# A change to a kernel

A Trainium2 kernel in Tile for eight cores. Each change is traced through the code before it is run; then its result is given, and at the end why.

## The inputs

From the reference program:

~~~python
D_MODEL = 1024
BATCH = 1
SEQ = 512
DEPTH = 2
CHUNK = 64
Q_BLOCK = 128
N_MIXERS = 3
D_FF = 2816
EPS = 1e-6
A_HEADS = 8
A_KV_HEADS = 2
A_GROUP = A_HEADS // A_KV_HEADS
A_HEAD_DIM = 128
IDX_HEADS = 8
IDX_DIM = 64
TOPK_MAX = 256
A_SIZES = (A_HEADS * A_HEAD_DIM, A_KV_HEADS * A_HEAD_DIM, A_KV_HEADS * A_HEAD_DIM, IDX_HEADS * IDX_DIM, IDX_DIM, IDX_HEADS)
B_HEADS = 8
B_HEAD_DIM = 128
B_SIZES = (B_HEADS * B_HEAD_DIM, B_HEADS * B_HEAD_DIM, B_HEADS * B_HEAD_DIM, B_HEADS, B_HEADS * B_HEAD_DIM)
C_HEADS = 4
C_KEY_DIM = D_MODEL // 2
C_VAL_DIM = D_MODEL
C_HK = C_KEY_DIM // C_HEADS
C_HV = C_VAL_DIM // C_HEADS
C_GATE_RANK = 16
C_GATE_TAU = 16.0
C_SIZES = (C_KEY_DIM, C_KEY_DIM, C_VAL_DIM, C_VAL_DIM, C_GATE_RANK)
N_A = len(range(0, DEPTH, N_MIXERS))
N_B = len(range(1, DEPTH, N_MIXERS))
N_C = len(range(2, DEPTH, N_MIXERS))
kernel_name = "hybrid_dsa_fox_gla_macaron_adaln"
_drawn_inputs = setup_float32
def setup_float32(seed: int = 0) -> dict:
    key = jax.random.key(0)
    ks = jax.random.split(key, 24)
    nrm = lambda k, shape, s: jax.random.normal(k, shape, jnp.float32) * s
    D = D_MODEL
    return {
        "x": nrm(ks[0], (BATCH, SEQ, D), 1.0),
        "c": nrm(ks[1], (BATCH, D), 1.0),
        "mod_w": nrm(ks[2], (DEPTH, D, 9 * D), 0.5 * D ** -0.5),
        "mod_b": nrm(ks[3], (DEPTH, 9 * D), 0.02),
        "ffn1_w_gu": nrm(ks[4], (DEPTH, D, 2 * D_FF), D ** -0.5),
        "ffn1_w_down": nrm(ks[5], (DEPTH, D_FF, D), D_FF ** -0.5),
        "ffn2_w_gu": nrm(ks[6], (DEPTH, D, 2 * D_FF), D ** -0.5),
        "ffn2_w_down": nrm(ks[7], (DEPTH, D_FF, D), D_FF ** -0.5),
        "post_gain": 1.0 + nrm(ks[8], (DEPTH, D), 0.02),
        "dsa_w_in": nrm(ks[9], (N_A, D, sum(A_SIZES)), D ** -0.5),
        "dsa_q_gain": 1.0 + nrm(ks[10], (N_A, A_HEAD_DIM), 0.02),
        "dsa_k_gain": 1.0 + nrm(ks[11], (N_A, A_HEAD_DIM), 0.02),
        "dsa_w_out": nrm(ks[12], (N_A, A_HEADS * A_HEAD_DIM, D), (A_HEADS * A_HEAD_DIM) ** -0.5),
        "fox_w_in": nrm(ks[13], (N_B, D, sum(B_SIZES)), D ** -0.5),
        "fox_f_bias": jax.random.uniform(ks[14], (N_B, B_HEADS), jnp.float32, 1.0, 4.0),
        "fox_q_gain": 1.0 + nrm(ks[15], (N_B, B_HEAD_DIM), 0.02),
        "fox_k_gain": 1.0 + nrm(ks[16], (N_B, B_HEAD_DIM), 0.02),
        "fox_w_out": nrm(ks[17], (N_B, B_HEADS * B_HEAD_DIM, D), (B_HEADS * B_HEAD_DIM) ** -0.5),
        "gla_w_in": nrm(ks[18], (N_C, D, sum(C_SIZES)), D ** -0.5),
        "gla_w_gate_up": nrm(ks[19], (N_C, C_GATE_RANK, C_KEY_DIM), C_GATE_RANK ** -0.5),
        "gla_b_gate": nrm(ks[20], (N_C, C_KEY_DIM), 0.1),
        "gla_o_gain": 1.0 + nrm(ks[21], (N_C, C_HV), 0.02),
        "gla_w_out": nrm(ks[22], (N_C, C_VAL_DIM, D), C_VAL_DIM ** -0.5),
    }
def setup_float32(seed=0):
    import zlib
    import numpy as np
    out = dict(_drawn_inputs(seed))
    spreads = {}
    factors = {'dsa_q_gain': 8.0, 'dsa_k_gain': 8.0, 'fox_q_gain': 21.596, 'fox_k_gain': 8.0}
    for name, (base, spread) in spreads.items():
        noise = np.random.default_rng([zlib.crc32(name.encode()), seed]).standard_normal(out[name].shape)
        drawn = base * np.exp(spread * noise) if base else spread * noise
        out[name] = __import__('jax').numpy.asarray(drawn.astype(out[name].dtype))
    for name, factor in factors.items():
        out[name] = (out[name] * factor).astype(out[name].dtype)
    return out
def setup_inputs():
    return {k: jnp.asarray(v).astype(jnp.bfloat16) for k, v in setup_float32(0).items()}
~~~

## The kernel

This version passes the check below. Parts that the changes do not touch are left out, as marked.

~~~python
import numpy as np
import ml_dtypes
import concourse.bass as bass
from concourse import mybir
AX = ("core_a", "core_b", "hbm")
RG = [list(range(8))]
F32 = mybir.dt.float32
F16 = mybir.dt.float16
BF = mybir.dt.bfloat16
ACT = mybir.ActivationFunctionType
ALU = mybir.AluOpType
AXX = mybir.AxisListType.X
EPS = 1e-6
NEG = -1e30
L_A2A = 2.8
L_AG = 2.5
L_KK = 2.0
HOP = 0.13
FILL = 0.6
def input_shard_spec():
    return {
        "ffn1_w_down": (None, AX, None),
        "ffn2_w_down": (None, AX, None),
    }
def tile_of(x):
    return x.tensor.name if hasattr(x, "tensor") else None
def size_of(ap):
    m = 1
    for d in ap.shape[1:]:
        m *= d
    return m
class Clocked:
    log = []
    def __init__(self, engine, kind):
        self.engine, self.kind = engine, kind
    def __getattr__(self, name):
        f = getattr(self.engine, name)
        def call(out, *args, **kw):
# ... lines 39 to 53 left out
            r = [x for x in map(tile_of, args + tuple(v for k, v in kw.items() if k != "accum_out")) if x]
            Clocked.log.append((self.kind, t, w, r))
            return f(out, *args, **kw)
        return call
class At:
    def __init__(self, t):
        self.t = t
POLL = object()
BULK = object()
def kernel(tc, ins, outs):
    nc = tc.nc
# ... lines 65 to 87 left out
    same = (row[:, None] == row[None, :]).astype(np.float32)
# ... lines 89 to 93 left out
    with tc.sbuf_pool(name="wt", bufs=1) as wt, \
# ... lines 95 to 97 left out
        epsc = st.tile([128, 1], F32, name="epsc")
        nc.vector.memset(epsc[:], EPS)
        rows = st.tile([32, 128], BF, name="rows")
        nc.vector.memset(rows[:], 0.0)
        nc.scalar.dma_start(out=rows[0:8, :], in_=ins["c"][0].rearrange("(k p) -> k p", p=128))
        ident_b = st.tile([128, 128], BF, name="ident_b")
# ... lines 104 to 107 left out
        xr = wt.tile([64, 1024], BF, name="xr", tag="wo1")
        chain = []
        def load(dst, src, free=False, **kw):
            d = nc.sync.dma_start(out=dst, in_=src, **kw)
            if not free:
                if len(chain) >= 2:
                    tc.add_manual_dep(d.ins, chain[-2].ins.name,
                                      mybir.DependencyInfo(mybir.DependencyClass.Sync, mybir.DependencyReason.DATA),
                                      reason="bounded loads in flight")
                chain.append(d)
        mod_groups = [(0, 0, 3), (0, 24, 6), (1, 0, 9)]
        mod_t, mod_b = [], []
        def mod_load(gi):
            layer, t0, T = mod_groups[gi]
            t = wt.tile([128, 8, T * 128], BF, name=f"modw{gi}", tag=("sh8", "sh12", "sh18")[gi])
            src = ins["mod_w"][layer].rearrange("(k p) f -> p k f", p=128)
            n = (1, 4, 8)[gi]
            for i in range(n):
                ks = slice(8 // n * i, 8 // n * (i + 1))
                load(t[:, ks], src[:, ks, bass.ds(pid * (T * 128) + t0 * 128, T * 128)], free=gi == 0)
            b = st.tile([1, T * 128], BF, name=f"modb{gi}")
            load(b[:], ins["mod_b"][layer:layer + 1, bass.ds(pid * (T * 128) + t0 * 128, T * 128)], free=gi == 0)
            mod_t.append(t)
            mod_b.append(b)
        ffn_w = {}
        def ffn_load(layer, which):
            g = wt.tile([128, 8, 352], BF, name=f"wg{layer}{which}", tag="wg", bufs=2)
            u = wt.tile([128, 8, 352], BF, name=f"wu{layer}{which}", tag="wu", bufs=2)
            d = wt.tile([128, 3, 1024], BF, name=f"wd{layer}{which}", tag="wd", bufs=2)
            src = ins[f"ffn{which}_w_gu"][layer].rearrange("(k p) f -> p k f", p=128)
            for t, o in ((g, 0), (u, 2816)):
                for k in (0, 4):
                    load(t[:, k:k + 4], src[:, k:k + 4, bass.ds(pid * 352 + o, 352)])
            sd = ins[f"ffn{which}_w_down"][layer]
            load(d[:, 0:2, :], sd[0:256, :].rearrange("(k p) d -> p k d", p=128))
            load(d[:96, 2, :], sd[256:352, :])
            ffn_w[(layer, which)] = (g, u, d)
# ... lines 145 to 149 left out
        widx = wt.tile([128, 8, 584], BF, name="widx")
        wiw = st.tile([128, 8, 8], BF, name="wiw")
        for i in range(2):
            load(widx[:, 4 * i:4 * i + 4], din[:, 4 * i:4 * i + 4, 1536:2120])
        wdup = wt.tile([128, 8, 9, 2, 64], BF, name="wdup", tag="sh18")
        mod_load(1)
        am_b = st.tile([128, 2, 128], BF, name="am_b")
        load(am_b[:], c_am[bass.ds(pid * 128, 128), :].rearrange("p (h n) -> p h n", h=2))
        fc_f = st.tile([128, 292], F32, name="fc_f")
        load(fc_f[:], c_fc[:, :])
        ii_f = fc_f[:, 0:32]
        wqkv = wt.tile([128, 3, 8, 128], BF, name="wqkv", tag="sh8")
# ... lines 162 to 165 left out
        ee_b = st.tile([128, 4, 224], BF, name="ee_b")
        load(ee_b[:], c_ee[:, :].rearrange("p (q n) -> p q n", q=4))
        wo0 = wt.tile([128, 1, 1024], BF, name="wo0")
# ... lines 169 to 171 left out
        ident = st.tile([128, 128], F16, name="ident")
        nc.vector.tensor_copy(ident[:], ident_b[:])
        ones_d = st.tile([128, 128], BF, name="ones_d")
        nc.vector.memset(ones_d[:], 1.0 / 1024)
        ones_h = st.tile([128, 128], BF, name="ones_h")
        nc.vector.memset(ones_h[:], 1.0 / 128)
        ones_64 = st.tile([128, 128], F16, name="ones_64")
        nc.vector.memset(ones_64[:], 1.0 / 64)
        one2 = st.tile([1, 2], F16, name="one2")
        nc.vector.memset(one2[:], 0.0)
        nc.vector.memset(one2[:, 0:1], 1.0)
        one1 = st.tile([1, 1], F32, name="one1")
        nc.vector.memset(one1[:], 1.0)
        PB = {"a": 2, "b": 2}
        cur = [0]
        written, used, freed, rings = {}, {}, {}, {}
        def ring(t, tag, bufs):
            q = rings.setdefault(tag, [])
            name = tile_of(t[:])
            if len(q) >= bufs:
                freed[name] = used.get(q[-bufs], 0.0) + HOP
            q.append(name)
            return t
        def pt(shape, dt=F32, tag="a"):
            t = tag if tag == "b" else tag + str(cur[0])
            return ring(ps.tile(shape, dt, name="ps_" + t, tag=t, bufs=PB[tag]), t, PB[tag])
        oacc = ps.tile([128, 2, 256], F32, name="oacc", bufs=1)
        idle = ps.tile([128, 512], F32, name="idle", bufs=1)
        zeros = st.tile([128, 512], BF, name="zeros")
        nc.vector.memset(zeros[:], 0.0)
        PE, DV, AC = Clocked(nc.tensor, "pe"), Clocked(nc.vector, "dve"), Clocked(nc.scalar, "act")
        def own(shape, dt, name, bufs=1):
            return ring(wk.tile(shape, dt, name=name + str(cur[0]), bufs=bufs), name + str(cur[0]), bufs)
        tri_b = cm_b = wf = wff = fb = wo1 = None
        def late_loads_fn():
            nonlocal tri_b, cm_b, wf, wff, fb, wo1
            tri_b = st.tile([128, 384], BF, name="tri_b")
            load(tri_b[:], c_tri[:, :])
            cm_b = st.tile([128, 128], BF, name="cm_b")
            load(cm_b[:], c_cm[:, :])
            fin = ins["fox_w_in"][0].rearrange("(k p) f -> p k f", p=128)
            wf = wt.tile([128, 4, 8, 128], BF, name="wf", tag="sh8")
            for i, o in enumerate((2048, 1024, 0, 3080)):
                load(wf[:, i], fin[:, :, bass.ds(pid * 128 + o, 128)])
            wff = st.tile([128, 8], BF, name="wff")
            load(wff[:].unsqueeze(2), fin[:, :, bass.ds(pid + 3072, 1)], allow_slow_non_contiguous=True)
            fb = st.tile([128, 1], BF, name="fb")
            load(fb[:], ins["fox_f_bias"][0:1, bass.ds(pid, 1)].to_broadcast([128, 1]))
            wo1 = wt.tile([128, 1, 1024], BF, name="wo1", tag="wo1")
            load(wo1[:, 0], ins["fox_w_out"][0][bass.ds(pid * 128, 128), :])
            ffn_load(1, 2)
        cps = pt([128, 8], BF, "b")
        PE.transpose(cps[:], rows[0:8], ident_b[0:8, 0:8])
        ccol = st.tile([128, 8], F32, name="ccol")
        DV.tensor_copy(ccol[:], cps[:])
        condf = st.tile([128, 8], F32, name="condf")
# ... lines 228 to 232 left out
        cond = st.tile([128, 8, 2], F16, name="cond")
        DV.tensor_copy(cond[:, :, 0], condf[:])
        DV.tensor_tensor(cond[:, :, 1], condf[:], cond[:, :, 0], ALU.subtract)
        xs = [st.tile([128, 8, 32], F32, name=f"xs{h}") for h in range(2)]
# ... lines 237 to 239 left out
        for h in range(2):
            DV.tensor_copy(xs[h][:], xps[:, :, 32 * h:32 * h + 32])
        def allgather(dst, src, stream=None):
            with tc.collective(replica_groups=RG, shared_outs=[dst], sems=1, stream=stream) as cc:
                n = cc.remote_dma_broadcast_einops(dst, src, remote_sem=cc.sems[0], repeat="R p f -> S p R f")
                cc.wait_inc(cc.sems[0], n, acquire=[dst])
        def alltoall(dst, src, stream=None):
            with tc.collective(replica_groups=RG, shared_outs=[dst], sems=1, stream=stream) as cc:
                n = cc.remote_dma_broadcast_einops(dst, src, remote_sem=cc.sems[0], rearrange="R p S f -> S p R f")
                cc.wait_inc(cc.sems[0], n, acquire=[dst])
        mods = [[st.tile([128, 8], F32, name=f"mods{l}{j}") for j in range(9)] for l in range(2)]
        def mod_compute(gi):
            layer, t0, T = mod_groups[gi]
            p = pt([128, T, 2], F32, "b")
            for t in range(T):
                for k in range(8):
                    PE.matmul(p[:, t, :], mod_t[gi][:, k, 128 * t:128 * t + 128], cond[:, k, :],
                                     start=(k == 0), stop=False)
                PE.matmul(p[:, t, :], mod_b[gi][:, 128 * t:128 * t + 128], one2[:], start=False, stop=True)
            yield 0.0
            psb = wk.tile([128, T, 2], F32, name="modsb")
            DV.tensor_copy(psb[:], p[:])
            o = wk.tile([128, T], F32, name=f"modo{gi}", bufs=1)
            DV.tensor_tensor(o[:], psb[:, :, 0], psb[:, :, 1], ALU.add)
            g = st.tile([128, 8, T], F32, name=f"modg{gi}")
            allgather(g[:], o[:], "m")
            return g
        def mod_finish(gi, g):
            layer, t0, T = mod_groups[gi]
            gf = g[:].rearrange("p r t -> p (r t)")
            for j in range(t0 // 8, (t0 + 8 * T) // 8):
                s = gf[:, 8 * j - t0:8 * j - t0 + 8]
                m = mods[layer][j]
                if j in (1, 4, 7):
                    DV.tensor_scalar(m[:], s, 1.0, None, ALU.add)
                elif j in (2, 8):
                    DV.tensor_scalar(m[:], s, 0.5, None, ALU.mult)
                else:
                    DV.tensor_copy(m[:], s)
        def mcol(layer, j, dt):
            return mods[layer][j][:, dt:dt + 1]
        def mvec(layer, j):
            return mods[layer][j][:].unsqueeze(2).to_broadcast([128, 8, 32])
        def rstd(src):
            sq = own([128, 8, 32], BF, name="sq")
            AC.activation(sq[:], src, ACT.Square)
            yield 0.0
            ms = pt([128, 32], F32, "b")
            for dt in range(8):
                PE.matmul(ms[:], ones_d[:], sq[:, dt, :], start=(dt == 0), stop=(dt == 7))
            yield 0.0
            r = own([128, 32], F32, name="rstd")
            rq = wk.tile([128, 32], F32, name="rq")
            AC.activation(rq[:], ms[:], ACT.Ln, bias=epsc[:])
            AC.activation(r[:], rq[:], ACT.Exp, scale=-0.5)
            yield 0.0
            return r
        def bc_r(r):
            return r[:].unsqueeze(1).to_broadcast([128, 8, 32])
        def norm_mod(layer, j, h, split=False):
            t = own([128, 8, 32], F32, name="nt")
            DV.tensor_tensor(t[:], xs[h][:], mvec(layer, j + 1), ALU.mult)
            yield None
            r = yield from rstd(xs[h][:])
            t2 = wk.tile([128, 8, 32], F32, name="nt2")
            DV.tensor_tensor(t2[:], t[:], bc_r(r), ALU.mult)
            hown = own([128, 8, 32], F16, name="hown")
            lo = None
            if not split:
                DV.tensor_tensor(hown[:], t2[:], mvec(layer, j), ALU.add)
            else:
                hf = wk.tile([128, 8, 32], F32, name="hf", bufs=1)
                lo = own([128, 8, 32], F16, name="hlo")
                DV.tensor_tensor(hf[:], t2[:], mvec(layer, j), ALU.add)
                DV.tensor_copy(hown[:], hf[:])
                DV.tensor_tensor(lo[:], hf[:], hown[:], ALU.subtract)
            G = own([128, 8, 256], F16, name="G", bufs=2)
            allgather(G[:], hown[:].rearrange("p a b -> p (a b)"), h)
            return G, hown, lo
        def gview(G, dt):
            return G[:].rearrange("p r (a b) -> p r a b", a=8)[:, :, dt, :]
        def rb(ap):
            return ap.rearrange("p (r b) -> p r b", r=8)
        def logistic(dst, src):
            AC.activation(dst, src, ACT.Exp, scale=-1.0)
            AC.activation(dst, dst, ACT.Ln, bias=1.0)
            AC.activation(dst, dst, ACT.Exp, scale=-1.0)
        def down_rs(layer, j_gate, h, d, rhs):
            send = own([128, 8, 8, 32], F16, name="send")
            def evac(pair, p):
                for q in range(2):
                    dt = 2 * pair + q
                    dst = send[:, :, dt, :]
                    src = p[:, q].rearrange("p (s b) -> p s b", s=8)
                    if q == 0:
                        AC.activation(dst, src, ACT.Copy, scale=mcol(layer, j_gate, dt))
                    else:
                        DV.tensor_scalar(dst, src, mcol(layer, j_gate, dt), None, ALU.mult)
            last = None
            for pair in range(4):
                yield BULK
                p = pt([128, 2, 256], F32, "a")
                for q in range(2):
                    dt = 2 * pair + q
                    for ft, (a, m) in enumerate(rhs):
                        PE.matmul(p[:, q], d[:m, ft, 128 * dt:128 * dt + 128], a,
                                  start=(ft == 0), stop=(ft == len(rhs) - 1))
                end = yield None
                if last:
                    yield At(last[2])
                    evac(*last[:2])
                    yield None
                last = (pair, p, end)
            yield At(last[2])
            evac(*last[:2])
            recv = own([128, 8, 256], F16, name="recv")
            alltoall(recv[:], send[:].rearrange("p s a b -> p s (a b)"), h)
            yield L_A2A
            acc = pt([128, 256], F32, "b")
            for r in range(8):
                PE.matmul(acc[:], ident[:], recv[:, r, :], start=(r == 0), stop=(r == 7))
            yield 0.0
            xv = xs[h][:].rearrange("p a b -> p (a b)")
            DV.tensor_tensor(xv, xv, acc[:], ALU.add)
            yield 0.0
        def ffn(layer, which, h, G, j_gate):
            g, u, d = ffn_w[(layer, which)]
            rhs = []
            def gate(p, aT, m):
                gx = own([128, 256], F32, name="gx")
                DV.tensor_scalar(gx[:m], p[:m, 0, :], -40.0, None, ALU.max)
                w2 = own([128, 256], F32, name="gu")
                DV.tensor_tensor(w2[:m], gx[:m], p[:m, 1, :], ALU.mult)
                s = own([128, 256], F32, name="silu")
                logistic(s[:m], gx[:m])
                yield 0.0
                DV.tensor_tensor(aT[:m, :], w2[:m], s[:m], ALU.mult)
            last = None
            for ft in range(3):
                m = 128 if ft < 2 else 96
                yield BULK
                aT = own([128, 256], F16, name=f"aT{ft}_")
                p = pt([128, 2, 256], F32, "a")
                for w_i, w in enumerate((g, u)):
                    if w_i:
                        yield None
                        yield BULK
                    for k in range(8):
                        PE.matmul(rb(p[:m, w_i, :]), w[:, k, 128 * ft:128 * ft + m], gview(G, k),
                                  start=(k == 0), stop=(k == 7))
                end = yield None
                if last:
                    yield At(last[3])
                    yield from gate(*last[:3])
                    yield None
                last = (p, aT, m, end)
                rhs.append((aT[:m, :], m))
            yield At(last[3])
            yield from gate(*last[:3])
            yield 0.0
            yield from down_rs(layer, j_gate, h, d, rhs)
        def proj(w, G):
            p = pt([128, 256], F32, "a")
            for k in range(8):
                PE.matmul(rb(p[:]), w[:, k, :], gview(G, k), start=(k == 0), stop=(k == 7))
            return p
        def headnorm_a(p):
            sq = own([128, 256], BF, name="hsq", bufs=2)
            AC.activation(sq[:], p[:], ACT.Square)
            return sq
        def headnorm_b(p, sq, gain, o):
            ms = pt([128, 256], F32, "b")
            PE.matmul(ms[:], ones_h[:], sq[:], start=True, stop=True)
            yield 0.0
            r = own([128, 256], F32, name="hr")
            AC.activation(r[:], ms[:], ACT.Ln, bias=epsc[:])
            AC.activation(r[:], r[:], ACT.Exp, scale=-0.5)
            yield 0.0
            DV.scalar_tensor_tensor(o, p[:], gain, r[:], ALU.mult, ALU.mult)
        def qkv(wq, wk_, wv, G, h, gq, gk, qn, knv):
            yield BULK
            pq = proj(wq, G)
            end = yield None
            yield BULK
            pk = proj(wk_, G)
            endk = yield None
            yield At(end)
            sq = headnorm_a(pq)
            yield 0.0
            yield from headnorm_b(pq, sq, gq, qn)
            yield BULK
            pv = proj(wv, G)
            endv = yield None
            yield At(endk)
            sk = headnorm_a(pk)
            yield 0.0
            yield from headnorm_b(pk, sk, gk, knv)
            yield At(endv)
            vf = own([128, 256], F16, name="vf")
            DV.tensor_copy(vf[:], pv[:])
            yield 0.0
            vp = pt([128, 2, 128], F16, "b")
            for b in range(2):
                PE.transpose(vp[:, b, :], vf[:, 128 * b:128 * b + 128], ident[:])
            yield 0.0
            vT = st.tile([128, 2, 128], F16, name=f"vT{h}")
            DV.tensor_copy(vT[:], vp[:])
            yield 0.0
            return vT
        def softmax(i, S):
            n = 128 * (i + 1)
            nm = own([128, 1], F32, name="nm")
            DV.tensor_reduce(nm[:], S[:, 0:n], AXX, ALU.max, negate=True)
            yield 0.0
            P = own([128, 512], F16, name="P", bufs=2)
            sm = own([128, 1], F32, name="sm", bufs=2)
            AC.activation(P[:, 0:n], S[:, 0:n], ACT.Exp, bias=nm[:], accum_out=sm[:])
            return P, sm
        def pv_apply(i, P, sm, vTs, oT):
# ... lines 459 to 467 left out
            PT = own([128, 4, 128], F16, name="PT")
# ... lines 469 to 473 left out
        def attend(h, logits, vTs):
            oT = oacc[:, h]
            sms = []
            for b in range(2):
                S = pt([128, 512], F32, "a")
# ... lines 479 to 489 left out
        def dup_index_weights():
            for k in range(0, 8, 2):
                for cp in range(2):
                    DV.tensor_copy(wdup[:, k:k + 2, :, cp, :], widx[:, k:k + 2, 0:576].rearrange("p k (h d) -> p k h d", d=64))
                yield 0.3
            DV.tensor_copy(wiw[:], widx[:, :, 576:584])
        kn0 = st.tile([128, 512], F16, name="kn0")
        D = {"KK": {}, "vT": {}}
        def dsa(h):
# ... lines 499 to 517 left out
            KK = st.tile([128, 8, 64], F16, name=f"KK{h}")
            allgather(KK[:], kk[:].rearrange("p a b -> p (a b)"), ("k", h))
            def landed():
                yield 0.8 + L_KK
                D["KK"][h] = KK
            spawn(landed())
            yield None
            qp = pt([128, 8, 2, 32], F32, "a")
            for hd in range(8):
                if hd % 4 == 0:
                    yield BULK
                for k in range(8):
                    PE.matmul(qp[:, hd].rearrange("p a b -> p (a b)"), wdup[:, k, hd].rearrange("p a b -> p (a b)"), hl[:, k].rearrange("p a b -> p (a b)"), start=(k == 0), stop=(k == 7))
# ... lines 531 to 538 left out
                                         wiw[:, k].rearrange("p (g t) -> p g t", t=4)[:, :, q],
                                         start=(n == 0), stop=(n == 15))
                        n += 1
            M["index", h] = 1
            yield 0.0
            qf = own([128, 8, 32], F32, name="qf")
            AC.copy(qf[:], qp[:, :, 1, :])
            yield 0.0
            DV.tensor_tensor(qf[:], qf[:], qp[:, :, 0, :], ALU.add)
# ... lines 548 to 550 left out
            iw = own([128, 2], F32, name="iw")
            DV.tensor_scalar(iw[:], wps[:], 8 ** -0.5 * 64 ** -0.5, None, ALU.mult)
            yield 0.0
            while h not in D["KK"] or 0 not in D["KK"]:
                yield POLL
            sp = pt([128, 128], F32, "a")
            rls = []
            for g in range(2):
                dp = pt([128, 512], F32, "a")
                for kh in range(h + 1):
                    kview = D["KK"][kh][:].rearrange("p r (z b) -> p r z b", z=2)
# ... lines 562 to 580 left out
            qn = st.tile([128, 256], F16, name=f"qn{h}")
            def select():
# ... lines 583 to 627 left out
                e = yield None
                DV.tensor_tensor_scan(pre[:np_], eq[:np_], eq[:np_], 0.0, ALU.add, ALU.max)
                e2 = yield None
                yield At(max(e, e2))
                room = own([128, 1], F32, name="room")
                DV.tensor_scalar(room[:np_], bp[:np_], 128.5, None, ALU.add)
                yield 0.0
                DV.scalar_tensor_tensor(pre[:np_], pre[:np_], room[:np_], eq[:np_], ALU.is_le, ALU.mult)
                yield 0.0
                bias = own([128, 128], BF, name="tkbias")
                DV.scalar_tensor_tensor(bias[:np_], pre[:np_], -1.0, gt[:np_], ALU.add, ALU.add)
                MB = wk.tile([np_, 8, 128], BF, name=f"MB{h}", bufs=1)
                allgather(MB[:], bias[:np_], h)
                yield L_KK + 0.2 * h
                return MB
            def project():
                D["vT"][h] = yield from qkv(wqkv[:, 0], wqkv[:, 1], wqkv[:, 2], G, h, qgs[:, 0:1], cols[:, 25:26], qn[:],
                                            kn0[:, 256 * h:256 * h + 256])
            spawn(project())
            MB = yield from select()
            while h not in D["vT"] or 0 not in D["vT"]:
                yield POLL
            def logits(S, b, n):
                PE.matmul(S[:, 0:n], qn[:, 128 * b:128 * b + 128], kn0[:, 0:n], start=True, stop=False)
                for q in range(n // 128):
                    for j in range(4):
                        PE.matmul(S[:, 128 * q:128 * q + 128], ee_b[0:np_, q, 96 - 32 * j:224 - 32 * j], MB[:, 4 * b + j, :],
                                  start=False, stop=(q == n // 128 - 1 and j == 3))
# ... lines 656 to 660 left out
        kn1 = st.tile([128, 512], F16, name="kn1")
        ncum = st.tile([128, 512], F16, name="ncum")
        X = {"vT": {}, "nh": {}, "cum": {}}
        def fox(h):
            G, _, _ = yield from norm_mod(1, 3, h)
# ... lines 666 to 674 left out
            qn = st.tile([128, 256], F16, name=f"qn{h}")
            def forget():
                zt = pt([128, 2], F32, "b")
                for b in range(2):
                    PE.matmul(zt[:, b:b + 1], zr[:, 128 * b:128 * b + 128], one1[:], start=True, stop=True)
                yield 0.0
                z = own([128, 2], F32, name="fz")
                DV.tensor_tensor(z[:], zt[:], fb[:].to_broadcast([128, 2]), ALU.add)
                a = own([128, 2], F32, name="fa")
                DV.scalar_tensor_tensor(a[:], z[:], -1.0, z[:], ALU.mult, ALU.max)
                yield 0.0
                AC.activation(a[:], a[:], ACT.Exp, scale=-1.0)
                AC.activation(a[:], a[:], ACT.Ln, bias=1.0)
                DV.tensor_scalar(z[:], z[:], 0.0, None, ALU.min)
                yield 0.0
                nlf = own([128, 2], F32, name="nlf")
                DV.tensor_tensor(nlf[:], a[:], z[:], ALU.subtract)
                nh = st.tile([128, 2, 2], F16, name=f"nh{h}")
                DV.tensor_copy(nh[:, 0, :], nlf[:])
                DV.tensor_tensor(nh[:, 1, :], nlf[:], nh[:, 0, :], ALU.subtract)
                X["nh"][h] = nh
                yield 0.0
                while 0 not in X["nh"]:
                    yield POLL
                cp = pt([128, 256], F32, "b")
                terms = [(X["nh"][0], tt, slice(0, 256), slice(128, 384)) for tt in range(2)] if h else []
                terms += [(nh, 0, slice(0, 256), slice(0, 256)), (nh, 1, slice(128, 256), slice(0, 128))]
                for ti, (src, tt, oc, tcs) in enumerate(terms):
                    for s in range(2):
                        PE.matmul(cp[:, oc], src[:, s, tt:tt + 1].to_broadcast([128, 128]), tri_b[:, tcs],
                                         start=(ti == 0 and s == 0), stop=(ti == len(terms) - 1 and s == 1))
                yield 0.0
                nv = ncum[:, 256 * h:256 * h + 256]
                DV.tensor_copy(nv, cp[:])
                DV.tensor_tensor(nv[64:128], cp[64:128], nv[64:128], ALU.subtract)
                yield 0.0
                X["cum"][h] = 1
            spawn(forget())
            X["vT"][h] = yield from qkv(wf[:, 2], wf[:, 1], wf[:, 0], G, h, qgs[:, 1:2], cols[:, 27:28], qn[:],
                                        kn1[:, 256 * h:256 * h + 256])
            yield BULK
            pg = proj(wf[:, 3], G)
            yield 0.0
            sg = own([128, 256], F32, name="sg")
            DV.tensor_scalar(sg[:], pg[:], -40.0, None, ALU.max)
            yield 0.0
            logistic(sg[:], sg[:])
            yield None
            while 0 not in X["vT"] or h not in X["cum"]:
                yield POLL
            def logits(S, b, n):
                PE.matmul(S[:, 0:n], qn[:, 128 * b:128 * b + 128], kn1[:, 0:n], start=True, stop=False)
                PE.matmul(S[:, 0:n], ones_64[:], ncum[:, 0:n], start=False, stop=False)
                PE.matmul(S[:, n - 128:n], ident_b[:], cm_b[:], start=False, stop=True)
            oT = yield from attend(h, logits, X["vT"])
            o = own([128, 256], F16, name="o")
            DV.tensor_tensor(o[:], oT, sg[:], ALU.mult)
            yield 0.0
            yield from down_rs(1, 5, h, wo1, [(o[:], 128)])
        def post(layer, h):
            pg = cols[:, 8 + 8 * layer:16 + 8 * layer].unsqueeze(2).to_broadcast([128, 8, 32])
            t = own([128, 8, 32], F32, name="nt")
            DV.tensor_tensor(t[:], xs[h][:], pg, ALU.mult)
            r = yield from rstd(xs[h][:])
            dst = xs[h] if layer == 0 else own([128, 8, 32], BF, name="xb")
            DV.tensor_tensor(dst[:], t[:], bc_r(r), ALU.mult)
            yield 0.0
            return dst
        def final(h):
            xb = yield from post(1, h)
            op = pt([32, 8, 128], BF, "b")
            for dt in range(8):
                PE.transpose(op[:, dt, :], xb[:, dt], ident_b[:])
            yield 0.0
            ob = wk.tile([32, 1024], BF, name="ob", bufs=1)
            DV.tensor_copy(ob[:], op[:].rearrange("p a b -> p (a b)"))
            full = wt.tile([32, 8, 1024], BF, name="full", tag="sh18")
            allgather(full[:], ob[:], h)
            nc.sync.dma_start(out=out[0, 256 * h:256 * h + 256, :].rearrange("(r i) d -> i r d", r=8), in_=full[:])
            yield 0.0
        live = []
        free = {"pe": 0.0, "dve": 0.0, "act": 0.0}
        class Stream:
            def __init__(self, gen, h, ready):
                self.gen, self.h, self.ready, self.send, self.rank, self.bulk = gen, h, ready, None, len(order), False
                order.append(self)
        order = []
        active = [None]
        def spawn(gen):
            live.append(Stream(gen, cur[0], active[0].end))
        def advance(s):
            gap = s.ready - free["pe"]
            if gap > 0.5:
                for _ in range(min(int(gap * FILL / 0.22), 40)):
                    nc.tensor.matmul(idle[:], zeros[:, 0:128], zeros[:], start=True, stop=True)
                free["pe"] = s.ready
            cur[0] = s.h
            active[0] = s
            s.end = s.ready
            Clocked.log.clear()
            try:
                y = s.gen.send(s.send)
            except StopIteration:
                live.remove(s)
                y = None
            end, kind = s.ready, None
            for e, d, w, r in Clocked.log:
                t = max(free[e], s.ready) if kind is None else free[e]
                for x in r:
                    if x in written:
                        te, ke = written[x]
                        t = max(t, te + (0.0 if ke == e == "pe" else HOP))
                for x in w:
                    t = max(t, freed.get(x, 0.0))
                t += d
                free[e] = t
                for x in w:
                    written[x] = (t, e)
                for x in w + r:
                    used[x] = t
                end = max(end, t)
                kind = e
            t = end
            s.send = s.end = t
            s.bulk = y is BULK
            if y is POLL:
                s.ready = t + 0.2
            elif isinstance(y, At):
                s.ready = max(s.ready, y.t)
            elif y is not None and y is not BULK:
                s.ready = t + (HOP if kind else 0.0) + y
        def drive(gen):
            while True:
                try:
                    next(gen)
                except StopIteration as e:
                    return e.value
        def run():
            while live:
                advance(min(live, key=lambda s: (max(s.ready, free["pe"] if s.bulk else 0.0), s.rank)))
        M = {}
        def mod_stream():
            yield 4.0
            yield from dup_index_weights()
            yield At(12.5)
            g = yield from mod_compute(1)
            yield L_KK
            mod_finish(1, g)
            M[1] = 1
            while ("index", 0) not in M or ("index", 1) not in M:
                yield POLL
            mod_load(2)
            yield 18.0
            g = yield from mod_compute(2)
            yield L_KK
            mod_finish(2, g)
            M[2] = 1
            while ("mixed", 1) not in M:
                yield POLL
            late_loads_fn()
        def stream(h):
            yield from ffn(0, 1, h, first[h], 2)
            while 1 not in M:
                yield POLL
            yield from dsa(h)
            M["mixed", h] = 1
            G, _, _ = yield from norm_mod(0, 6, h)
            yield L_AG
            yield from ffn(0, 2, h, G, 8)
            yield from post(0, h)
            while 2 not in M:
                yield POLL
            G, _, _ = yield from norm_mod(1, 0, h)
            yield L_AG
            yield from ffn(1, 1, h, G, 2)
            yield from fox(h)
            G, _, _ = yield from norm_mod(1, 6, h)
            yield L_AG
            yield from ffn(1, 2, h, G, 8)
            yield from final(h)
        ET = mybir.EngineType
        with tc.manual_schedule(engines={ET.PE, ET.DVE, ET.Activation}):
            first = []
            for h in range(2):
# ... lines 859 to 862 left out
                G = own([128, 8, 256], F16, name="G", bufs=2)
# ... lines 864 to 876 left out
            cols = st.tile([128, 32], F32, name="cols")
            DV.tensor_copy(cols[:], cps2[:])
            qgs = st.tile([128, 2], F32, name="qgs")
            DV.tensor_scalar(qgs[:, 0:1], cols[:, 24:25], 128 ** -0.5, None, ALU.mult)
            DV.tensor_scalar(qgs[:, 1:2], cols[:, 26:27], 128 ** -0.5, None, ALU.mult)
            free.update(pe=0.0, dve=0.0, act=0.0)
            for h, gen in enumerate((stream(0), stream(1), mod_stream())):
                live.append(Stream(gen, min(h, 1), 0.0))
            run()
~~~

## The check

Each version is built for the chip and then run in the instruction-level simulator with its race detector on. The run must end, and the outputs must be finite and agree with the reference within bounds. A version can fail by a data race, a semaphore race, a deadlock, NaN or inf, wrong values, a read of memory that it has not written, or a refusal by the build. The simulator fills memory that was never written with NaN and refuses most reads of bytes that still belong to an earlier tile. Tile gives a tile its slot at its first write; tiles of one tag take their slots in the order in which the code first writes them, while other ready work may be reordered; a deadlock over slots is found when the kernel is built.

## Change 1, to the kernel above

~~~diff
--- before.py
+++ after.py
@@ -56,9 +56,11 @@
             return f(out, *args, **kw)
         return call
 class At:
-    def __init__(self, t):
+    def __init__(self, *t):
         self.t = t
-POLL = object()
+class Wait:
+    def __init__(self, *keys):
+        self.keys = keys
 BULK = object()
 def kernel(tc, ins, outs):
     nc = tc.nc
@@ -289,7 +291,7 @@
                 PE.matmul(ms[:], ones_d[:], sq[:, dt, :], start=(dt == 0), stop=(dt == 7))
             yield 0.0
             r = own([128, 32], F32, name="rstd")
-            rq = wk.tile([128, 32], F32, name="rq")
+            rq = own([128, 32], F32, name="rq")
             AC.activation(rq[:], ms[:], ACT.Ln, bias=epsc[:])
             AC.activation(r[:], rq[:], ACT.Exp, scale=-0.5)
             yield 0.0
@@ -301,14 +303,14 @@
             DV.tensor_tensor(t[:], xs[h][:], mvec(layer, j + 1), ALU.mult)
             yield None
             r = yield from rstd(xs[h][:])
-            t2 = wk.tile([128, 8, 32], F32, name="nt2")
+            t2 = own([128, 8, 32], F32, name="nt2")
             DV.tensor_tensor(t2[:], t[:], bc_r(r), ALU.mult)
             hown = own([128, 8, 32], F16, name="hown")
             lo = None
             if not split:
                 DV.tensor_tensor(hown[:], t2[:], mvec(layer, j), ALU.add)
             else:
-                hf = wk.tile([128, 8, 32], F32, name="hf", bufs=1)
+                hf = t2
                 lo = own([128, 8, 32], F16, name="hlo")
                 DV.tensor_tensor(hf[:], t2[:], mvec(layer, j), ALU.add)
                 DV.tensor_copy(hown[:], hf[:])
@@ -520,6 +522,7 @@
             def landed():
                 yield 0.8 + L_KK
                 D["KK"][h] = KK
+                flag("KK", h)
             spawn(landed())
             yield None
             qp = pt([128, 8, 2, 32], F32, "a")
@@ -539,7 +542,7 @@
                                          wiw[:, k].rearrange("p (g t) -> p g t", t=4)[:, :, q],
                                          start=(n == 0), stop=(n == 15))
                         n += 1
-            M["index", h] = 1
+            flag("index", h)
             yield 0.0
             qf = own([128, 8, 32], F32, name="qf")
             AC.copy(qf[:], qp[:, :, 1, :])
@@ -551,8 +554,7 @@
             iw = own([128, 2], F32, name="iw")
             DV.tensor_scalar(iw[:], wps[:], 8 ** -0.5 * 64 ** -0.5, None, ALU.mult)
             yield 0.0
-            while h not in D["KK"] or 0 not in D["KK"]:
-                yield POLL
+            yield Wait(("KK", h), ("KK", 0))
             sp = pt([128, 128], F32, "a")
             rls = []
             for g in range(2):
@@ -628,7 +630,7 @@
                 e = yield None
                 DV.tensor_tensor_scan(pre[:np_], eq[:np_], eq[:np_], 0.0, ALU.add, ALU.max)
                 e2 = yield None
-                yield At(max(e, e2))
+                yield At(e, e2)
                 room = own([128, 1], F32, name="room")
                 DV.tensor_scalar(room[:np_], bp[:np_], 128.5, None, ALU.add)
                 yield 0.0
@@ -643,10 +645,10 @@
             def project():
                 D["vT"][h] = yield from qkv(wqkv[:, 0], wqkv[:, 1], wqkv[:, 2], G, h, qgs[:, 0:1], cols[:, 25:26], qn[:],
                                             kn0[:, 256 * h:256 * h + 256])
+                flag("vT", h)
             spawn(project())
             MB = yield from select()
-            while h not in D["vT"] or 0 not in D["vT"]:
-                yield POLL
+            yield Wait(("vT", h), ("vT", 0))
             def logits(S, b, n):
                 PE.matmul(S[:, 0:n], qn[:, 128 * b:128 * b + 128], kn0[:, 0:n], start=True, stop=False)
                 for q in range(n // 128):
@@ -693,9 +695,9 @@
                 DV.tensor_copy(nh[:, 0, :], nlf[:])
                 DV.tensor_tensor(nh[:, 1, :], nlf[:], nh[:, 0, :], ALU.subtract)
                 X["nh"][h] = nh
-                yield 0.0
-                while 0 not in X["nh"]:
-                    yield POLL
+                flag("nh", h)
+                yield 0.0
+                yield Wait(("nh", 0))
                 cp = pt([128, 256], F32, "b")
                 terms = [(X["nh"][0], tt, slice(0, 256), slice(128, 384)) for tt in range(2)] if h else []
                 terms += [(nh, 0, slice(0, 256), slice(0, 256)), (nh, 1, slice(128, 256), slice(0, 128))]
@@ -708,10 +710,11 @@
                 DV.tensor_copy(nv, cp[:])
                 DV.tensor_tensor(nv[64:128], cp[64:128], nv[64:128], ALU.subtract)
                 yield 0.0
-                X["cum"][h] = 1
+                flag("cum", h)
             spawn(forget())
             X["vT"][h] = yield from qkv(wf[:, 2], wf[:, 1], wf[:, 0], G, h, qgs[:, 1:2], cols[:, 27:28], qn[:],
                                         kn1[:, 256 * h:256 * h + 256])
+            flag("fvT", h)
             yield BULK
             pg = proj(wf[:, 3], G)
             yield 0.0
@@ -720,8 +723,7 @@
             yield 0.0
             logistic(sg[:], sg[:])
             yield None
-            while 0 not in X["vT"] or h not in X["cum"]:
-                yield POLL
+            yield Wait(("fvT", 0), ("cum", h))
             def logits(S, b, n):
                 PE.matmul(S[:, 0:n], qn[:, 128 * b:128 * b + 128], kn1[:, 0:n], start=True, stop=False)
                 PE.matmul(S[:, 0:n], ones_64[:], ncum[:, 0:n], start=False, stop=False)
@@ -731,17 +733,54 @@
             DV.tensor_tensor(o[:], oT, sg[:], ALU.mult)
             yield 0.0
             yield from down_rs(1, 5, h, wo1, [(o[:], 128)])
-        def post(layer, h):
-            pg = cols[:, 8 + 8 * layer:16 + 8 * layer].unsqueeze(2).to_broadcast([128, 8, 32])
+        def post_gain(layer):
+            return cols[:, 8 + 8 * layer:16 + 8 * layer].unsqueeze(2).to_broadcast([128, 8, 32])
+        def post_norm(h):
+            x1 = own([128, 8, 32], F32, name="nt")
+            DV.tensor_tensor(x1[:], xs[h][:], post_gain(0), ALU.mult)
+            sq = own([128, 8, 32], BF, name="sq")
+            AC.activation(sq[:], xs[h][:], ACT.Square)
+            yield 0.0
+            sg = own([128, 8, 32], BF, name="sqg")
+            AC.activation(sg[:], x1[:], ACT.Square)
+            yield 0.0
+            ms = pt([128, 2, 32], F32, "b")
+            for i, q in enumerate((sq, sg)):
+                for dt in range(8):
+                    PE.matmul(ms[:, i, :], ones_d[:], q[:, dt, :], start=(dt == 0), stop=(dt == 7))
+            e1 = yield None
+            t2 = own([128, 8, 32], F32, name="nt2")
+            DV.tensor_tensor(t2[:], x1[:], mvec(1, 1), ALU.mult)
+            yield At(e1)
+            ln = own([128, 32], F32, name="pnl")
+            r1 = own([128, 32], F32, name="rstd")
+            r1s = own([128, 32], F32, name="pns")
+            AC.activation(ln[:], ms[:, 0, :], ACT.Ln, bias=epsc[:])
+            AC.activation(r1s[:], ln[:], ACT.Exp, scale=-1.0)
+            AC.activation(r1[:], ln[:], ACT.Exp, scale=-0.5)
+            yield 0.0
+            v = own([128, 32], F32, name="pnv")
+            DV.tensor_tensor(v[:], ms[:, 1, :], r1s[:], ALU.mult)
+            yield 0.0
+            AC.activation(v[:], v[:], ACT.Ln, bias=epsc[:])
+            AC.activation(v[:], v[:], ACT.Exp, scale=-0.5)
+            e2 = yield None
+            DV.tensor_tensor(xs[h][:], x1[:], bc_r(r1), ALU.mult)
+            yield At(e2)
+            DV.tensor_tensor(v[:], v[:], r1[:], ALU.mult)
+            DV.tensor_tensor(t2[:], t2[:], bc_r(v), ALU.mult)
+            hown = own([128, 8, 32], F16, name="hown")
+            DV.tensor_tensor(hown[:], t2[:], mvec(1, 0), ALU.add)
+            G = own([128, 8, 256], F16, name="G", bufs=2)
+            allgather(G[:], hown[:].rearrange("p a b -> p (a b)"), h)
+            return G
+        def final(h):
             t = own([128, 8, 32], F32, name="nt")
-            DV.tensor_tensor(t[:], xs[h][:], pg, ALU.mult)
+            DV.tensor_tensor(t[:], xs[h][:], post_gain(1), ALU.mult)
             r = yield from rstd(xs[h][:])
-            dst = xs[h] if layer == 0 else own([128, 8, 32], BF, name="xb")
-            DV.tensor_tensor(dst[:], t[:], bc_r(r), ALU.mult)
-            yield 0.0
-            return dst
-        def final(h):
-            xb = yield from post(1, h)
+            xb = own([128, 8, 32], BF, name="xb")
+            DV.tensor_tensor(xb[:], t[:], bc_r(r), ALU.mult)
+            yield 0.0
             op = pt([32, 8, 128], BF, "b")
             for dt in range(8):
                 PE.transpose(op[:, dt, :], xb[:, dt], ident_b[:])
@@ -755,14 +794,19 @@
         live = []
         free = {"pe": 0.0, "dve": 0.0, "act": 0.0}
         class Stream:
-            def __init__(self, gen, h, ready):
-                self.gen, self.h, self.ready, self.send, self.rank, self.bulk = gen, h, ready, None, len(order), False
-                order.append(self)
-        order = []
-        active = [None]
+            def __init__(self, gen, h, ready, name):
+                self.gen, self.h, self.ready, self.name = gen, h, ready, name
+                self.send, self.bulk, self.wait, self.kids = None, False, (), 0
+        raised, active = {}, [None]
+        flags_now = []
+        def flag(*key):
+            flags_now.append(key)
         def spawn(gen):
-            live.append(Stream(gen, cur[0], active[0].end))
+            p = active[0]
+            live.append(Stream(gen, cur[0], p.ready, p.name + "abcd"[p.kids]))
+            p.kids += 1
         def advance(s):
+            s.ready = max([s.ready] + [raised[k] for k in s.wait])
             gap = s.ready - free["pe"]
             if gap > 0.5:
                 for _ in range(min(int(gap * FILL / 0.22), 40)):
@@ -770,38 +814,42 @@
                 free["pe"] = s.ready
             cur[0] = s.h
             active[0] = s
-            s.end = s.ready
+            before = len(live)
             Clocked.log.clear()
+            flags_now.clear()
             try:
                 y = s.gen.send(s.send)
             except StopIteration:
                 live.remove(s)
+                before -= 1
                 y = None
-            end, kind = s.ready, None
+            t, kind = s.ready, None
             for e, d, w, r in Clocked.log:
-                t = max(free[e], s.ready) if kind is None else free[e]
+                b = max(free[e], s.ready) if kind is None else free[e]
                 for x in r:
                     if x in written:
                         te, ke = written[x]
-                        t = max(t, te + (0.0 if ke == e == "pe" else HOP))
+                        b = max(b, te + (0.0 if ke == e == "pe" else HOP))
                 for x in w:
-                    t = max(t, freed.get(x, 0.0))
-                t += d
-                free[e] = t
+                    b = max(b, freed.get(x, 0.0))
+                b += d
+                free[e] = b
                 for x in w:
-                    written[x] = (t, e)
+                    written[x] = (b, e)
                 for x in w + r:
-                    used[x] = t
-                end = max(end, t)
+                    used[x] = b
+                t = max(t, b)
                 kind = e
-            t = end
-            s.send = s.end = t
+            for k in flags_now:
+                raised[k] = t
+            for c in live[before:]:
+                c.ready = t
+            s.send = t
             s.bulk = y is BULK
-            if y is POLL:
-                s.ready = t + 0.2
-            elif isinstance(y, At):
-                s.ready = max(s.ready, y.t)
-            elif y is not None and y is not BULK:
+            s.wait = y.keys if isinstance(y, Wait) else ()
+            if isinstance(y, At):
+                s.ready = max(s.ready, *y.t)
+            elif isinstance(y, float):
                 s.ready = t + (HOP if kind else 0.0) + y
         def drive(gen):
             while True:
@@ -811,40 +859,35 @@
                     return e.value
         def run():
             while live:
-                advance(min(live, key=lambda s: (max(s.ready, free["pe"] if s.bulk else 0.0), s.rank)))
-        M = {}
+                c = [s for s in live if all(k in raised for k in s.wait)]
+                advance(min(c, key=lambda s: (max([s.ready, free["pe"] if s.bulk else 0.0] + [raised[k] for k in s.wait]), s.name)))
         def mod_stream():
             yield 4.0
             yield from dup_index_weights()
-            yield At(12.5)
+            yield 5.0
             g = yield from mod_compute(1)
             yield L_KK
             mod_finish(1, g)
-            M[1] = 1
-            while ("index", 0) not in M or ("index", 1) not in M:
-                yield POLL
+            flag("mod", 1)
+            yield Wait(("index", 0), ("index", 1))
             mod_load(2)
             yield 18.0
             g = yield from mod_compute(2)
             yield L_KK
             mod_finish(2, g)
-            M[2] = 1
-            while ("mixed", 1) not in M:
-                yield POLL
+            flag("mod", 2)
+            yield Wait(("mixed", 1))
             late_loads_fn()
         def stream(h):
             yield from ffn(0, 1, h, first[h], 2)
-            while 1 not in M:
-                yield POLL
+            yield Wait(("mod", 1))
             yield from dsa(h)
-            M["mixed", h] = 1
+            flag("mixed", h)
             G, _, _ = yield from norm_mod(0, 6, h)
             yield L_AG
             yield from ffn(0, 2, h, G, 8)
-            yield from post(0, h)
-            while 2 not in M:
-                yield POLL
-            G, _, _ = yield from norm_mod(1, 0, h)
+            yield Wait(("mod", 2))
+            G = yield from post_norm(h)
             yield L_AG
             yield from ffn(1, 1, h, G, 2)
             yield from fox(h)
@@ -881,5 +924,5 @@
             DV.tensor_scalar(qgs[:, 1:2], cols[:, 26:27], 128 ** -0.5, None, ALU.mult)
             free.update(pe=0.0, dve=0.0, act=0.0)
             for h, gen in enumerate((stream(0), stream(1), mod_stream())):
-                live.append(Stream(gen, min(h, 1), 0.0))
+                live.append(Stream(gen, min(h, 1), 0.0, str(h)))
             run()
~~~

### Trace

1. Hunks in order.
 - `At` takes `*t`; `POLL` becomes a class `Wait(*keys)`.
 - `rstd`: `rq` goes through `own`, so it is `rq0`/`rq1` with one buffer each.
 - `norm_mod`: `nt2` goes through `own`; `hf` becomes an alias of `t2`.
 - `dsa`, `fox`: dictionary polls become `flag(...)` and `yield Wait(...)`; `At(e, e2)` replaces the max.
 - `post` is split into `post_gain`, `post_norm` (layer 0, fused with the next norm) and an inlined part of `final`. New tiles: `sqg`, `pnl`, `pns`, `pnv`; PSUM `ms` is [128,2,32] F32 in tag "b".
 - `Stream`, `spawn`, `advance`, `run`: flags, names, child ready times.
 - `mod_stream`: `At(12.5)` becomes `5.0`. `stream` calls `post_norm` in place of `post` and `norm_mod(1, 0, h)`.

2. `At`. Every use passes numbers, for example `At(last[2])`, `At(end)`, `At(e1)`, `At(e, e2)`. `s.ready = max(s.ready, *y.t)` unpacks one or two. Each value comes from `s.send = t`, delivered by `s.gen.send(s.send)`. This closes.

3. Other yields. Does `isinstance(y, float)` drop any? The printed yields are `0.0`, `0.3`, `4.0`, `5.0`, `18.0`, `L_A2A`, `L_AG`, `L_KK`, `0.8 + L_KK` and `L_KK + 0.2 * h`, all floats. `BULK` and `None` leave `s.ready`, as the older branch did. The left-out parts of `attend`, `pv_apply` and `select` are not visible. A missed delay would alter only modelled issue time, since Tile derives the waits from accesses.

4. `rq` with one buffer per half. Among the streams, only the main stream of a half calls `rstd`, so `rq0` is written by Ln and read by the next Exp before the next call. The successor's first write lies after that read on the same engine list, and Tile places the wait. No cycle arises.

5. `hf = t2`. `DV.tensor_tensor(hf[:], t2[:], mvec(layer, j), ALU.add)` is in place. Could the vector engine's halves collide? The Trainium skill's Vector page gives `tensor_tensor` no two-port mode, and each element is read at the address it is written to. Afterwards `hown` is the fp16 cast and `lo` is `hf - hown`; both follow the add on DVE, ordered by tile dependencies. `t2` is not needed unsummed later, and only `G, hown, lo` are returned. Values are unchanged.

6. Flags, raisers against waiters. `("KK",h)`: raised in `landed` after `D["KK"][h] = KK`. `("index",h)`: after the index matmuls. `("vT",h)`: in `project`, after the assignment. `("nh",h)`: after `X["nh"][h] = nh`. `("cum",h)`, `("fvT",h)`, `("mixed",h)`, `("mod",1)`, `("mod",2)` all have a raiser before or concurrent with their waiter. Does any waiter wait on something only it could raise later? `forget(0)` waits on `("nh",0)`, raised by itself one step earlier. `stream(h)` waits for `("mod",2)`, raised after both index flags, which come inside `dsa`, before that wait. `mod_stream` then waits for `("mixed",1)`, raised by `stream(1)` before its own mod-2 wait. The graph is acyclic, so `c` in `run` stays non-empty.

7. Flags raised on the last step. `project` ends with `flag("vT", h)` and StopIteration; `live.remove(s)` runs, `y = None`, and then `for k in flags_now: raised[k] = t` still executes. `landed` is the same. No flag is lost, because `flags_now.clear()` precedes the send.

8. Children. `before = len(live)` is reduced by one on StopIteration, so `live[before:]` holds exactly the appended children. Printed spawns for a main stream: `landed`, `project`, `forget`, giving "a", "b", "c"; "abcd" has four. Hidden lines might contain another, which still fits. `active[0].end` and `order` have no remaining printed user.

9. Emission-order hazards in `fox`. The old test `0 not in X["vT"] or h not in X["cum"]` becomes `Wait(("fvT", 0), ("cum", h))`: the same events. For h=1, `ncum[:, 0:n]` also covers the half that `forget(0)` writes, and no flag names it. `forget(0)` follows `("nh",0)` by a few steps, while half 1 must still do its own `cp`, copies, projections, gate and `logistic`. With earliest-ready selection, half 0's short chain comes first; this order is modelled rather than forced. `kn1[0:256]` and `vT0` precede `("fvT",0)`.

10. `late_loads_fn` sets `wf`, `fb` and `tri_b`. Could `fox(0)` start while they are None? After mod 2, `stream(0)` still has `post_norm`, `L_AG`, a full ffn with `L_A2A`, then another norm and a gather. `("mixed",1)` must be raised by then; half 1 trails by far less in the printed schedule. `ffn_load(1,2)` takes the slots of (0,2), whose readers may be emitted later; the load sits on the sync queue, and those readers need nothing behind it. The mod loads were issued earlier.

11. `post_norm` algebra. With x1 = x·g, r1 = exp(−½ ln(ms0+eps)) and r1s = 1/(ms0+eps), the new residual is x1·r1, whose mean square is ms1·r1s. `v` = rsqrt of that plus eps, then `v·r1`. `t2 = x1·mvec(1,1)·v·r1 + mvec(1,0)`. This equals post-norm followed by `norm_mod(1,0)`, with scale j+1 = 1 and shift j = 0. Squares are rounded to bf16 as before, and averaged over 1024.

12. Accesses in `post_norm`. Square reads `xs[h]` before `DV.tensor_tensor(xs[h][:], x1[:], bc_r(r1), ALU.mult)` is traced; Tile tracks the write-after-read. `x1` is read again only for that product, and `t2` already holds its copy. `r1` is written before `yield 0.0`. `mods[1][0]` and `mods[1][1]` are written by `mod_finish(2, g)` before `flag("mod", 2)`. `DV.tensor_tensor(v[:], ms[:, 1, :], r1s[:], ...)` has one PSUM input, within the skill's PSUM rule.

13. PSUM `ms`. Two groups share one bank: i=0 runs k=0..7 with start and stop, then i=1. The second start clears bits over the bank, but group 0 is complete and its data stays, per the PSUM page. ACT reads `ms[:, 0]`, then DVE `ms[:, 1]`; Tile serialises accesses to the bank.

14. Slot deadlock in tag "b", two buffers. `ms` stays open over a PE, an ACT and a DVE step. Could a third "b" tile be written and read ahead of its reader? After mod 2 the mod stream uses no "b". If both halves wake on `("mod",2)`, `ms` of each half gives two tiles, filling exactly two slots. If half 1 still runs `down_rs`, its `acc` is read one step on, and its next tile comes after two squares, later than half 0's `v`. The modelled schedule can shift this, but it issues in time order, so no inversion appears.

15. `final` and space. `xb` is written before the transposes; `full` keeps tag `sh18`. New SBUF per half is 512 + 3·128 = 896 bytes, with `hf`'s 1 KiB removed; growth is small.

16. Weighing. No printed line yields a fault. The riskiest new access is the longer-lived `ms`, closed by `yield Wait(("mod", 2))` removing the third user, with the step order covering the rest. What remains is a slot deadlock from a shifted order, or a hidden use of a removed name. The forecast is a pass.

Verdict before the run: it passes the check (chance of passing: 83 in 100).

### Result

The version passed the check.

## Why change 1 passed

A near version deadlocked:

~~~text
concourse.bass_interp.DeadlockException: Deadlock detected!
Tile nt20_712 (needed by I-714, InstTensorTensor from kernel.py::56) is waiting for a slot of tag 'nt20' (without tag= or offset=, a tile's tag is its name) of pool 'wk' (bufs=1); all of that tag's slots are held by nt20_709.
Tile modw2_1087 (needed by I-1088, InstDMACopy from kernel.py::113) is waiting for a slot of tag 'sh18' of pool 'wt' (bufs=1); all of that tag's slots are held by wdup_141.
If the tiles on a line above must be live at the same time, raise bufs= for their tag or give some of them another tag.
[cut]
~~~

From that version to this one:

~~~diff
--- before.py
+++ after.py
@@ -311,5 +311,5 @@
                 DV.tensor_tensor(hown[:], t2[:], mvec(layer, j), ALU.add)
             else:
-                hf = own([128, 8, 32], F32, name="nt2")
+                hf = t2
                 lo = own([128, 8, 32], F16, name="hlo")
                 DV.tensor_tensor(hf[:], t2[:], mvec(layer, j), ALU.add)
~~~

The near version broke in the split branch of `norm_mod`. `own` gives `t2` the tag `nt2` plus the half number, with `bufs=1`. The add then reads `t2` and writes `hf`. In this version `hf = t2`, so the add is in place and needs no second slot.

The near version wrote `hf = own([128, 8, 32], F32, name="nt2")`. `DV.tensor_tensor(hf[:], t2[:], ...)` is that tile's first write and also the last reader of the old `t2`. It needs the slot that only its own completion can free.

The message fits: `nt20_712`, needed by I-714 (`InstTensorTensor`), waits on `nt20_709`, which holds the only slot of `nt20`. It does not name the source line (56 is the `Clocked` wrapper), but the one line that differs makes the pair `hf` against `t2`, and the 0 in `nt20` is the half. The line on `modw2_1087` and `wdup_141` is likely downstream: the readers of `wdup` also take `hl`, which presumably comes from the blocked `lo`.

The rule comes from the statement under "The check" that a slot is taken at the first write, and from the message. The kernel before the change kept `hf` under its own tag `hf`. In place is also sound by value: the Trainium skill's Vector engine page gives `tensor_tensor` no two-port mode.

On a chip. No chip run of this version is shown, and a pass in the simulator leaves that open.

The trace in hindsight. The forecast was right. Step 5 came nearest, settling the values of the in-place add, but never asked about the one slot of `nt2`. Step 16 ranked PSUM `ms` riskiest instead.

Step 9, "no flag names it", is false: `forget(0)` raises `("cum", 0)`; only half 1's wait omits it. Step 15, "New SBUF per half is 512 + 3·128 = 896 bytes", is false: `own` also makes per-half `rq` (128) and `nt2` (1024), so 2048 unpadded, against shared tiles whose buffer count is not printed.

Step 3's "would alter only modelled issue time" is too narrow: `run` picks the next stream by those times, so a missed delay could also change the emission order on which steps 9 and 14 rest. Step 11 puts the shift into `t2`; the code leaves `t2` as the product and adds `mvec(1, 0)` into `hown`. Step 12's "copy" of `x1` in `t2` is `x1` times `mvec(1, 1)`.

Steps 9, 10 and 14 rested on guessed timing, and the "printed schedule" of step 10 is not printed; steps 3 and 8 touched left-out lines. The pass settles their doubts for this built schedule only.

To carry over. When a temporary is moved to a one-buffer tag, check whether the instruction that first writes it also reads the previous tile of that tag. Such an instruction waits for itself unless the operation reuses the same tile in place.
